# A change to a kernel

A Trainium2 kernel in raw Bass. Each change is traced through the code before it is run; then its result is given, and at the end why.

## The inputs

From the reference program:

~~~python
D_MODEL = 1024
BATCH = 1
SEQ = 512
DEPTH = 1
HEAD_DIM = 64
ATT_WIDTH = D_MODEL // 2
RWKV_WIDTH = D_MODEL - ATT_WIDTH
ATT_HEADS = ATT_WIDTH // HEAD_DIM
RWKV_HEADS = RWKV_WIDTH // HEAD_DIM
MIX_WIDTH = ATT_WIDTH + RWKV_WIDTH
DILATED_PATTERNS = ((128, 1), (512, 4), (2048, 16))
DECAY_LORA = 64
AAA_LORA = 64
GATE_LORA = 128
SHIFT_WIDTH = 3 * RWKV_WIDTH + DECAY_LORA + AAA_LORA + GATE_LORA
IN_WIDTH = 3 * ATT_WIDTH + SHIFT_WIDTH
PEER_N_KEYS = 128
PEER_N_EXPERTS = PEER_N_KEYS * PEER_N_KEYS
PEER_HEADS = 8
PEER_KEY_DIM = 256
PEER_TOPK = 16
PEER_TOKEN_BLOCK = 128
NORM_EPS = 1e-6
LNX_EPS = 64e-5
MASK_VALUE = -1e30
RET_W = 3 * D_MODEL // 8
RET_HEADS = RET_W // HEAD_DIM
HGRN_W = 3 * D_MODEL // 8
HGRN_HEADS = HGRN_W // HEAD_DIM
HGRN_DK = HEAD_DIM
GLA_W = D_MODEL // 4
GLA_HEADS = GLA_W // HEAD_DIM
GLA_DK = HEAD_DIM // 2
GLA_QK = GLA_HEADS * GLA_DK
GLA_GATE_RANK = 16
GLA_TAU = 16.0
D_MIX = RET_W + HGRN_W + GLA_W
CHUNK = 64
ROPE_BASE = 10000.0
def setup_inputs(seed=0):
    out = dict(first_inputs(seed))
    for name, value in second_inputs(seed + 1).items():
        if name != "x":
            out[name + "_2"] = value
    return out
def setup_inputs(seed=0):
    import zlib
    import numpy as np
    out = dict(_drawn_inputs(seed))
    spreads = {}
    factors = {'norm1_g': 4.017,
     'q_norm_g': 8.0,
     'k_norm_g': 8.0,
     'w_decay_up': 6.894,
     'k_k': 3.93,
     'k_a': 3.237,
     'lnx_g': 8.0,
     'lnx_b': 8.0,
     'norm2_g': 8.0,
     'peer_w_query': 3.061,
     'peer_sub_keys1': 3.006,
     'peer_sub_keys2': 3.229,
     'peer_u': 3.38,
     'peer_v': 3.004,
     'norm_mix_2': 5.812,
     'norm_ffn_2': 6.405,
     'ret_norm_2': 8.0,
     'hgrn_norm_2': 8.0,
     'gla_ba_2': 8.0,
     'gla_norm_2': 8.0,
     'router_group_b_2': 8.0,
     'router_expert_b_2': 34.868,
     'norm_final_2': 8.861}
    for name, (base, spread) in spreads.items():
        noise = np.random.default_rng([zlib.crc32(name.encode()), seed]).standard_normal(out[name].shape)
        drawn = base * np.exp(spread * noise) if base else spread * noise
        out[name] = jnp.asarray(drawn.astype(out[name].dtype))
    for name, factor in factors.items():
        out[name] = (out[name] * factor).astype(out[name].dtype)
    return out
~~~

## The kernel

This version passes the check below. Parts that the changes do not touch are left out, as marked.

~~~python
from contextlib import ExitStack
import math
import numpy as np
import concourse.bass as bass
from concourse import mybir
ALU = mybir.AluOpType
ACT = mybir.ActivationFunctionType
AX = mybir.AxisListType
F32 = mybir.dt.float32
I32 = mybir.dt.int32
U32 = mybir.dt.uint32
P = 128
S = 512
TT = S // P
D = 1024
KD = D // P
HD = 64
# ... lines 18 to 20 left out
N_EXPERTS, N_GROUPS, PER_GROUP, D_EXPERT = 32, 4, 8, 256
# ... lines 22 to 24 left out
MOE_RING = 3
# ... lines 26 to 37 left out
def constant_tables():
# ... lines 39 to 51 left out
    dist = np.abs(tq - t)
    count = sum(((dist % d == 0) & (dist <= w // 2)).astype(np.float32) for w, d in ((128, 1), (512, 4), (2048, 16)))
# ... lines 54 to 79 left out
class Core:
    def __init__(self, nc, dram, ctx):
        self.nc, self.dram, self.ctx = nc, dram, ctx
        self.names = {}
        self.bank = [ctx.enter_context(nc.psum_tensor(f"bank{i}", [P, S], F32)) for i in range(8)]
    def sb(self, name, shape, dt=F32, ctx=None):
        n = self.names[name] = self.names.get(name, 0) + 1
        name = name if n == 1 else f"{name}_{n}"
        return (ctx or self.ctx).enter_context(self.nc.sbuf_tensor(name, shape, dt))
    def sems(self, ctx, *names):
        found = [ctx.enter_context(self.nc.semaphore(n)) for n in names]
        self.clear(found)
        return found if len(found) > 1 else found[0]
# ... lines 93 to 95 left out
            def _(sp):
                for s in sems:
                    sp.sem_clear(s)
    def col(self, name, i=0, n=1):
        at = VEC_AT[name][0]
        return self.vec[:, at + i:at + i + n] if isinstance(i, int) else self.vec[:, bass.ds(i + at, n)]
# ... lines 102 to 114 left out
class WeightRing:
    def __init__(self, core, items):
        self.core, self.items, self.issued = core, items, 0
        self.slots = core.sb("weight_slots", [P, RING, KD * S])
        self.loaded = [core.ctx.enter_context(core.nc.semaphore(f"weight_loaded{i}")) for i in range(RING)]
# ... lines 120 to 136 left out
def stage_load(core):
    nc = core.nc
    core.x = core.sb("x", [P, KD, S])
    core.vec = core.sb("vec", [P, NVEC])
    core.ident = core.sb("ident", [P, P])
    core.ones = core.sb("ones", [P, P])
    core.headones = core.sb("headones", [P, P])
    core.cond = core.sb("cond", [P, 2 * KD])
    core.mod = core.sb("mod", [P, 12 * KD])
    core.gain = core.sb("gain", [P, 4 * KD])
    n_rows = -(-(MOE_TILES + MOE_RING) * MOE_T // P) * P
    core.dispatched = nc.dram_tensor("dispatched", (n_rows, D), F32, kind="Internal").ap()
    core.answered = nc.dram_tensor("answered", (MOE_TILES * MOE_T, D), F32, kind="Internal").ap()
    with ExitStack() as st:
        in_loaded = core.sems(st, "in_loaded")
        with nc.Block() as block:
            @block.sync
            def _(sp):
                sp.dma_start(core.vec[:, :], core.dram["vec"]).then_inc(in_loaded, 16)
                core.ring.load(sp, RING)
            @block.scalar
            def _(act):
                act.dma_start(core.x[:, :, :], core.dram["xT"].rearrange("(k p) t -> p k t", p=P)).then_inc(in_loaded, 16)
                act.dma_start(core.ident[:, :], core.dram["ident"]).then_inc(in_loaded, 16)
                act.dma_start(core.ones[:, :], core.dram["ones"]).then_inc(in_loaded, 16)
                act.dma_start(core.headones[:, :], core.dram["headones"]).then_inc(in_loaded, 16)
                act.wait_ge(in_loaded, 80)
                act.activation(core.cond[:, :], core.vec[:, 0:2 * KD], ACT.Silu)
def stage_modulation(core, b, first):
    nc, ring = core.nc, core.ring
    n_items = 12
    with ExitStack() as st:
        acc = core.sb("mod_acc", [P, 2, 2, S], ctx=st)
        weighed, summed, mod_added = core.sems(st, "weighed", "summed", "mod_added")
        out = core.bank[0]
        mod = core.mod[:, 48 * b:48 * b + 48]
        with nc.Block() as block:
            @block.sync
            def _(sp):
                ring.load(sp, first + n_items + RING)
            @block.tensor
            def _(pe):
                for i in range(n_items):
                    pe.wait_ge(ring.used, first + i + 1)
                    for f in range(4):
                        for odd in range(2):
                            mm = pe.matmul(out[:, 4 * i + f:4 * i + f + 1], acc[:, i % 2, odd, f * P:f * P + P],
                                           core.ones[:, 0:1], start=odd == 0, stop=odd == 1)
                    mm.then_inc(summed, 1)
            @block.vector
            def _(dve):
                for i in range(n_items):
                    ring.arrived(dve, first + i)
                    w = ring.view(first + i)
                    if i >= 2:
                        dve.wait_ge(summed, i - 1)
# ... lines 193 to 201 left out
                dve.wait_ge(summed, n_items)
                dve.tensor_tensor(mod, out[:, 0:48], core.col("ada_b" if b == 0 else "b_ada_2", 0, 48),
# ... lines 204 to 206 left out
                for j in range(2):
                    dve.scalar_tensor_tensor(out=core.gain[:, (2 * b + j) * KD:(2 * b + j + 1) * KD],
                                             in0=mod[:, 8 + 24 * j:16 + 24 * j], scalar=1.0, in1=core.col(g[j], 0, 8),
                                             op0=ALU.add, op1=ALU.mult)
def stage_norm(core, out, gain, shift):
    nc, x, total = core.nc, core.x, core.bank[0]
    with ExitStack() as st:
        rms = core.sb("rms", [P, S], ctx=st)
        squared, summed, rooted, scaled, shifted = core.sems(
            st, "squared", "summed", "rooted", "scaled", "shifted")
        with nc.Block() as block:
            @block.scalar
            def _(act):
                for k in range(KD):
                    act.activation(out[:, k, :], x[:, k, :], ACT.Square).then_inc(squared, 1)
                act.wait_ge(summed, 1)
                act.activation(rms[:, :], total[:, :], ACT.Sqrt, scale=1.0 / D, bias=1e-6).then_inc(rooted, 1)
                if shift is not None:
                    for k in range(KD):
                        act.wait_ge(scaled, k + 2)
                        act.activation(out[:, k, :], out[:, k, :], ACT.Identity, bias=shift[:, k:k + 1]).then_inc(shifted, 1)
            @block.tensor
            def _(pe):
                for k in range(KD):
                    pe.wait_ge(squared, k + 1)
                    mm = pe.matmul(total[:, :], core.ones[:, :], out[:, k, :], start=k == 0, stop=k == KD - 1)
                mm.then_inc(summed, 1)
            @block.vector
            def _(dve):
                dve.wait_ge(rooted, 1)
                dve.reciprocal(rms[:, :], rms[:, :]).then_inc(scaled, 1)
                dve.wait_ge(scaled, 1)
                for k in range(KD):
                    dve.scalar_tensor_tensor(out=out[:, k, :], in0=x[:, k, :], scalar=gain[:, k:k + 1], in1=rms[:, :],
                                             op0=ALU.mult, op1=ALU.mult).then_inc(scaled, 1)
def stage_project(core, first, plan, rhs, only_dve=False):
    nc, ring = core.nc, core.ring
    units = []
    for i, (kind, evac) in enumerate(plan):
        n = ring.items[first + i].shape[1]
# ... lines 247 to 253 left out
    with ExitStack() as st:
        bank_full, act_emptied, dve_emptied = core.sems(st, "bank_full", "act_emptied", "dve_emptied")
        def evacuate(eng, parity, emptied):
            for u, (_, kind, f, rows, width, evac) in enumerate(units):
                if only_dve and parity or not only_dve and u % 2 == parity:
                    eng.wait_ge(bank_full, u + 1)
                    evac(eng, core.bank[u % NB][0:rows, 0:width], f).then_inc(emptied, 1)
        with nc.Block() as block:
            @block.sync
            def _(sp):
                ring.load(sp, first + len(plan) + RING)
            @block.tensor
            def _(pe):
                for u, (i, kind, f, rows, width, _) in enumerate(units):
                    ring.arrived(pe, first + i)
# ... lines 269 to 273 left out
                    w = ring.view(first + i)
# ... lines 275 to 280 left out
                    mm.then_inc(bank_full, 1)
                    if u + 1 == len(units) or units[u + 1][0] != i:
                        pe.wait_ge(bank_full, u + 1)
                        pe.sem_inc(ring.used, 1)
            @block.scalar
            def _(act):
                evacuate(act, 0, act_emptied)
            @block.vector
            def _(dve):
                evacuate(dve, 1, dve_emptied)
def copy_to(dest):
    def evac(eng, psum, f):
        d = dest(f)
        if eng.engine == mybir.EngineType.Activation:
            return eng.activation(d, psum, ACT.Copy)
        return eng.tensor_copy(d, psum)
    return evac
def stage_attention(core, qk, v, att):
    nc = core.nc
    with ExitStack() as st:
# ... lines 301 to 311 stand in the diff
        top = core.sb("top", [P, 8], ctx=st)
# ... lines 313 to 322 stand in the diff
            def _(sp):
                sp.dma_start(dist[:, :, :], core.dram["dist"]).then_inc(tables, 16)
                sp.dma_start(count[:, :, :], core.dram["count"]).then_inc(tables, 16)
                sp.dma_start(slopes[:, :], core.dram["slopes"]).then_inc(tables, 16)
                rows = core.dispatched.rearrange("(n p) d -> p n d", p=P)
                for n in range(0, rows.shape[1], KD // 2):
# ... lines 329 to 338 stand in the diff
            core.clear(sems)
# ... lines 340 to 379 stand in the diff
                        pe.wait_ge(copied, 4 * h + 4)
# ... lines 381 to 437 stand in the diff
                sp.wait_ge(slots_filled, 16 * n_fills)
def inputs_to_dram(inputs):
    a = {k: np.asarray(v) for k, v in inputs.items()}
    cols = []
    for name, n in VEC_COLS:
        flat = a[name].reshape(-1)
        if name in ("q_norm_g", "k_norm_g"):
            flat = np.tile(flat, 2)
        cols.append(flat.reshape(n, P).T)
    rows = lambda name: a[name][0]
    dram = {"vec": np.concatenate(cols, 1), "xT": a["x"][0].T, "positions": a["positions_2"]}
    for name, src in (("ada_w", "ada_w"), ("ada_w2", "w_ada_2"), ("w_in", "w_in"), ("w_in2", "w_in_2"), ("w_out", "w_out"),
                      ("w_out2", "w_out_2"), ("w_query", "peer_w_query"), ("g_up", "g_up"), ("wa2", "gla_wa2_2")):
        dram[name] = rows(src)
# ... lines 452 to 464 left out
        core = Core(nc, dram, ctx)
# ... lines 466 to 468 left out
        core.ring = WeightRing(core, cuts(dram["ada_w"], [512] * 12) + cuts(dram["ada_w2"], [512] * 12)
                               + cuts(dram["w_in"], IN1) + cuts(dram["w_out"], [512] * 2)
                               + cuts(dram["w_query"], [512] * 4) + cuts(dram["w_in2"], IN2)
                               + cuts(dram["w_out2"], [512] * 2))
# ... lines 473 to 479 left out
        with nc.Block() as block:
            @block.sync
            def _(sp):
                for i in range(max(0, ring.issued - RING), ring.issued):
                    ring.arrived(sp, i)
def first_block(core, first):
    nc = core.nc
    mixed = core.mixed = core.sb("mixed", [P, KD, S])
    with ExitStack() as st:
        zr = core.sb("zr", [P, 14, S], ctx=st)
        with ExitStack() as s2:
            qk = core.sb("qk", [P, KD, S], ctx=s2)
            v = core.sb("v", [P, TT, S], ctx=s2)
            h = mixed
# ... lines 494 to 510 stand in the diff
                ring.load(sp, first + 4 + RING)
            @block.tensor
            def _(pe):
                for u in range(N):
                    ring.arrived(pe, first + u // 4)
                    if u >= 6:
                        pe.wait_ge(emptied, u - 5)
                    w = ring.view(first + u // 4)
                    for k in range(KD):
                        mm = pe.matmul(core.bank[u % 6][:, :], w[:, k, (u % 4) * P:(u % 4) * P + P], h[:, k, :],
                                       start=k == 0, stop=k == KD - 1)
                    mm.then_inc(bank_full, 1)
# ... lines 523 to 532 stand in the diff
            def _(dve):
# ... lines 534 to 540 stand in the diff
                                             in1=zr[:, u, 1:S], op0=ALU.mult, op1=ALU.add).then_inc(left, 1)
                    dve.wait_ge(left, u + 1)
                    dve.scalar_tensor_tensor(out=zr[:, u, 0:S - 1], in0=ps[:, 1:S], scalar=core.col("mu_next", u),
                                             in1=zr[:, u, 0:S - 1], op0=ALU.mult, op1=ALU.add).then_inc(emptied, 1)
def stage_rwkv(core, zr, mixed):
    nc = core.nc
    R, K, V = 0, 4, 8
    with ExitStack() as st:
        sig = core.sb("decay_sig", [P, 8, S], ctx=st)
        a = core.sb("a", [P, 8, S], ctx=st)
        kk = core.sb("kk", [P, 4, S], ctx=st)
        sel = core.sb("rwkv_cols", [P, 4, 6], ctx=st)
        restart = core.sb("restart", [P, S], ctx=st)
        stage_rwkv_inputs(core, zr, sig, a, kk, sel, restart)
        for rev in range(2):
            stage_rwkv_scan(core, zr, sig, a, kk, sel, restart, mixed, rev)
        stage_rwkv_output(core, zr, a, sel, mixed)
def stage_rwkv_inputs(core, zr, sig, a, kk, sel, restart):
    nc = core.nc
    with ExitStack() as st:
        lora = core.sb("lora", [P, 2 * S], ctx=st)
        low = core.sb("low", [HD, S], ctx=st)
        sq = core.sb("kk_sq", [P, 2, S], ctx=st)
        loaded, squashed, bank_full, emptied, made, squared, kk_full, clamped, rooted, inverted = core.sems(
            st, "lora_loaded", "squashed", "bank_full", "emptied", "kk_made", "squared", "kk_full", "clamped", "rooted", "inverted")
        UNITS = [(d, f, which) for d in range(2) for f in range(4) for which in range(2)]
        with nc.Block() as block:
            @block.sync
            def _(sp):
                sp.dma_start(lora[0:HD, :], core.dram["decay_up"]).then_inc(loaded, 16)
                sp.dma_start(lora[HD:P, :], core.dram["a_up"]).then_inc(loaded, 16)
                sp.dma_start(restart[:, :], core.dram["restart"]).then_inc(loaded, 16)
                sp.wait_ge(loaded, 48)
            @block.scalar
            def _(act):
                act.activation(low[:, :], zr[0:HD, 12, :], ACT.Tanh).then_inc(squashed, 1)
                for u, (d, f, which) in enumerate(UNITS):
                    act.wait_ge(bank_full, u + 1)
                    dest, bias = (sig, "w_decay0") if which == 0 else (a, "a_gate0")
                    act.activation(dest[:, 4 * d + f, :], core.bank[u % 6][:, :], ACT.Sigmoid,
                                   bias=core.col(bias, 4 * d + f)).then_inc(emptied, 1)
                for f in range(4):
                    act.wait_ge(made, f + 1)
                    if f >= 2:
                        act.wait_ge(inverted, 2 * f - 2)
                    act.activation(sq[:, f % 2, :], kk[:, f, :], ACT.Square).then_inc(squared, 1)
                    act.wait_ge(clamped, f + 1)
                    act.activation(sq[:, f % 2, :], sq[:, f % 2, :], ACT.Sqrt).then_inc(rooted, 1)
            @block.tensor
            def _(pe):
                pe.wait_ge(loaded, 48)
                pe.wait_ge(squashed, 1)
                for u, (d, f, which) in enumerate(UNITS):
                    if u >= 6:
                        pe.wait_ge(emptied, u - 5)
                    w = lora[HD * which:HD * which + HD, d * S + f * P:d * S + f * P + P]
                    rhs = low[:, :] if which == 0 else zr[HD:P, 12, :]
                    pe.matmul(core.bank[u % 6][:, :], w, rhs, start=True, stop=True).then_inc(bank_full, 1)
                for f in range(4):
                    pe.wait_ge(squared, f + 1)
                    pe.matmul(core.bank[6 + f % 2][:, :], core.headones[:, :], sq[:, f % 2, :], start=True, stop=True).then_inc(kk_full, 1)
            @block.vector
            def _(dve):
                for f in range(4):
                    dve.tensor_scalar(kk[:, f, :], zr[:, 4 + f, :], core.col("k_k", f), None, ALU.mult).then_inc(made, 1)
                for i, name in ((0, "k_a"), (3, "r_k"), (4, "lnx_g"), (5, "lnx_b")):
                    dve.tensor_copy(sel[:, :, i], core.col(name, 0, 4))
                dve.tensor_scalar(sel[:, :, 1], core.col("k_a", 0, 4), -1.0, 1.0, ALU.mult, ALU.add)
                dve.tensor_scalar(sel[:, :, 2], core.col("k_a", 0, 4), 0.5, None, ALU.mult)
                for f in range(4):
                    dve.wait_ge(kk_full, f + 1)
                    dve.tensor_scalar(sq[:, f % 2, :], core.bank[6 + f % 2][:, :], 1e-12, None, ALU.max).then_inc(clamped, 1)
                    dve.wait_ge(rooted, f + 1)
                    dve.reciprocal(sq[:, f % 2, :], sq[:, f % 2, :]).then_inc(inverted, 1)
                    dve.wait_ge(inverted, 2 * f + 1)
                    dve.tensor_tensor(kk[:, f, :], kk[:, f, :], sq[:, f % 2, :], ALU.mult).then_inc(inverted, 1)
def stage_rwkv_scan(core, zr, sig, a, kk, sel, restart, mixed, rev):
    nc, bank = core.nc, core.bank
# ... lines 619 to 622 left out
    with ExitStack() as st:
# ... lines 624 to 645 left out
        names = ("rwkv_tables", "summed", "raised", "v_staged", "ops_dve", "ops_pool", "turned", "turn_copied", "cols_staged",
                 "filled0", "filled1", "evac0", "evac1", "copied0", "copied1", "unit0", "unit1", "state0", "state1", "y_stored")
        sems = core.sems(st, *names)
        (tables, summed, raised, v_staged, ops_dve, ops_pool, turned, turn_copied, cols_staged,
         f0, f1, d0, d1, a0, a1, u0, u1, s0, s1, y_stored) = sems
        filled, evac, copied, unit, stated = [f0, f1], [d0, d1], [a0, a1], [u0, u1], [s0, s1]
# ... lines 652 to 661 left out
            def _(sp):
                sp.dma_start(masks[:, :, :], core.dram["rw_rev" if rev else "rw_fwd"]).then_inc(tables, 16)
                sp.wait_ge(tables, 16)
        with nc.Fori(0, 4) as f:
            core.clear(sems)
            row = lambda t, first: t[:, bass.ds(f + first, 1), :].rearrange("p a t -> p (a t)")
            with nc.Block() as block:
                @block.vector
                def _(dve):
                    dve.tensor_copy(cols[:, :], row(sel, 0)).then_inc(cols_staged, 1)
                    dve.tensor_tensor_scan(e1, restart[:, :], row(sig, 4 * rev), 0.0, ALU.mult, ALU.add).then_inc(summed, 1)
                    dve.wait_ge(summed, 1)
                    dve.tensor_copy(total[:, :], e1[:, P - 1:S:P]).then_inc(summed, 1)
                    dve.wait_ge(summed, 2)
                    dve.scalar_tensor_tensor(out=four(e1), in0=repeat(total[:, :], P), scalar=-0.5, in1=four(e1),
                                             op0=ALU.mult, op1=ALU.add).then_inc(summed, 1)
                    dve.wait_ge(summed, 3)
                    dve.tensor_tensor(e2, e1, row(sig, 4 * rev), ALU.subtract).then_inc(summed, 1)
                    dve.tensor_tensor(step[:, 0:TT - 1], total[:, 0:TT - 1], total[:, 1:TT], ALU.add).then_inc(summed, 1)
                    dve.wait_ge(cols_staged, 1)
                    dve.tensor_scalar(kappa, row(a, 4 * rev), cols[:, 0:1], cols[:, 1:2], ALU.mult, ALU.add).then_inc(summed, 1)
                    dve.wait_ge(summed, 6)
                    dve.tensor_tensor(kappa, kappa, row(zr, K), ALU.mult).then_inc(summed, 1)
                    dve.wait_ge(raised, 2)
                    dve.scalar_tensor_tensor(out=alpha, in0=row(kk, 0), scalar=-1.0, in1=p_prev, op0=ALU.mult, op1=ALU.mult).then_inc(ops_dve, 1)
                    dve.wait_ge(ops_pool, 1)
                    dve.wait_ge(raised, 3)
                    dve.tensor_tensor(beta, beta, p_inv, ALU.mult).then_inc(ops_dve, 1)
                    dve.wait_ge(summed, 7)
# ... lines 691 to 711 left out
                    for n, i in enumerate(order):
# ... lines 713 to 719 left out
                        for h in range(2):
                            r = slice(HD * h, HD * h + HD)
# ... lines 722 to 864 left out
def stage_rwkv_output(core, zr, a, sel, mixed):
    nc, bank = core.nc, core.bank
    with ExitStack() as st:
# ... lines 868 to 871 left out
        sq = core.sb("y_sq", [P, S], ctx=st)
        bonus = core.sb("bonus", [P, S], ctx=st)
        cols = core.sb("out_cols", [P, 6], ctx=st)
        sems = core.sems(st, "g_loaded", "cols_staged", "gate_staged", "y_summed", "centred", "squared", "sq_summed", "rooted",
                         "inverted", "normed", "rates", "weighed", "b_summed", "bonused", "added", "gated", "stored")
# ... lines 877 to 880 left out
            def _(sp):
                sp.dma_start(g_up[:, :], core.dram["g_up"]).then_inc(g_loaded, 16)
                sp.wait_ge(g_loaded, 16)
            @block.scalar
            def _(act):
                act.activation(gate_in[:, :], zr[:, 13, :], ACT.Sigmoid)
# ... lines 887 to 891 left out
                def _(pe):
                    pe.matmul(bank[0][:, :], core.headones[:, :], row(mixed, 4), start=True, stop=True).then_inc(y_summed, 1)
                    pe.wait_ge(gate_staged, 1)
                    pe.matmul(bank[3][:, :], g_w[:, :], gate_in[:, :], start=True, stop=True).then_inc(gated, 1)
                    pe.wait_ge(squared, 1)
                    pe.matmul(bank[1][:, :], core.headones[:, :], sq[:, :], start=True, stop=True).then_inc(sq_summed, 1)
                    pe.wait_ge(weighed, 4)
                    pe.matmul(bank[2][:, :], core.headones[:, :], bonus[:, :], start=True, stop=True).then_inc(b_summed, 1)
                @block.gpsimd
                def _(pool):
                    pool.tensor_tensor(bonus[:, :], row(a, 0), row(a, 4), ALU.add).then_inc(rates, 1)
                    pool.tensor_copy(g_w[:, :], g_up[:, bass.ds(f * P, P)]).then_inc(gate_staged, 1)
                @block.scalar
                def _(act):
                    act.wait_ge(centred, 1)
                    act.activation(sq[:, :], yc[:, :], ACT.Square).then_inc(squared, 1)
                    act.wait_ge(sq_summed, 1)
                    act.activation(sq[:, :], bank[1][:, :], ACT.Sqrt, scale=1.0 / HD, bias=64e-5).then_inc(rooted, 1)
# ... lines 910 to 962 left out
def stage_peer_scores(core, q, h2, sc, hN):
    nc, bank = core.nc, core.bank
    with ExitStack() as st:
        keys = core.sb("peer_keys", [P, 2 * N_KEYS], ctx=st)
        keys_loaded, bank_full, act_emptied, dve_emptied = core.sems(st, "keys_loaded", "bank_full", "act_emptied", "dve_emptied")
# ... lines 968 to 977 left out
            def _(sp):
                sp.dma_start(keys[:, :], core.dram["keys"]).then_inc(keys_loaded, 16)
                sp.wait_ge(keys_loaded, 16)
# ... lines 981 to 996 left out
            def _(act):
                for u in range(0, len(units), 2):
                    act.wait_ge(bank_full, u + 1)
                    act.activation(dest(units[u]), bank[u % 6][:, :], ACT.Copy).then_inc(act_emptied, 1)
            @block.vector
            def _(dve):
                for u in range(1, len(units), 2):
                    dve.wait_ge(bank_full, u + 1)
                    dve.tensor_copy(dest(units[u]), bank[u % 6][:, :]).then_inc(dve_emptied, 1)
def stage_peer_topk(core, sc, scratch, idx, gates):
# ... lines 1007 to 1009 left out
    with ExitStack() as st:
# ... lines 1011 to 1024 left out
        sems = core.sems(st, "iota_loaded", "row_staged", "topk_step", "shifted", "raised")
        iota_loaded, row_staged, topk_step, shifted, raised = sems
        with nc.Block() as block:
            @block.sync
            def _(sp):
                sp.dma_start(iota[:, :], core.dram["iota16"]).then_inc(iota_loaded, 16)
                sp.wait_ge(iota_loaded, 16)
        heads = lambda ap: ap.rearrange("p (h k) -> p h k", h=PEER_HEADS)
        with nc.Fori(0, TT) as i:
            core.clear(sems)
            with nc.Block() as block:
                @block.gpsimd
                def _(pool):
                    pool.tensor_copy(row[:, :, :].rearrange("p r n -> p (r n)"),
                                     sc[:, bass.ds(i, 1), :, :].rearrange("p a r n -> p (a r n)")).then_inc(row_staged, 1)
                @block.scalar
                def _(act):
                    act.wait_ge(shifted, 1)
                    act.activation(best[:, :, :], best[:, :, :], ACT.Exp).then_inc(raised, 1)
                @block.vector
                def _(dve):
# ... lines 1046 to 1068 left out
                    flat = pos[:, :, :].rearrange("p h k -> p (h k)")
# ... lines 1070 to 1091 left out
    nc, bank, x = core.nc, core.bank, core.x
# ... lines 1093 to 1206 left out
def flat(ap):
    return ap.rearrange("p a t -> p (a t)")
class HeadTail:
    NAMES = ("o_full", "o_copied", "o_squared", "o_summed", "o_rooted", "o_inverted", "o_scaled", "gate_raised", "o_stored")
    def __init__(self, core, st, scratch=None):
        self.core = core
        if scratch is None:
            scratch = core.sb("head_scratch", [P, 3, S], ctx=st)
        self.o, self.sq, self.gate = [scratch[:, i, :] for i in range(3)]
        self.gain = core.sb("head_gain", [P, 1], ctx=st)
        self.sems = core.sems(st, *self.NAMES)
# ... lines 1218 to 1246 left out
def stage_retention(core, zt, v, mixed):
    nc, bank = core.nc, core.bank
    with ExitStack() as st:
# ... lines 1250 to 1255 left out
        vs = core.sb("v_pair2", [P, TT, P], ctx=st)
        score = core.sb("ret_score", [P, 2, TT, S], ctx=st)
        stage_rotary(core, cos, sin, decay, rot)
        tail = HeadTail(core, st)
        sems = core.sems(st, "turned", "cos_done", "sin_done", "rotated", "v_staged", "scored", "decayed")
        turned, cos_done, sin_done, rotated, v_staged, scored, decayed = sems
        o_full = tail.sems[0]
        UNITS = [(h, j) for h in range(2) for j in range(TT)]
# ... lines 1264 to 1267 left out
                def _(pool):
                    for w in range(2):
                        pool.tensor_tensor(qr[:, w, :], flat(zt[:, bass.ds(i + 3 * w, 1), :]), cos[:, :], ALU.mult).then_inc(cos_done, 1)
                    pool.tensor_copy(vs[:, :, :], v[:, :, bass.ds(i * P, P)]).then_inc(v_staged, 1)
                @block.scalar
                def _(act):
                    tail.on_scalar(act, 0, bank[4:6], zt[:, bass.ds(i + 6, 1), :], core.col("ret_norm_2", i))
# ... lines 1275 to 1323 left out
            def _(sp):
                sp.dma_start(pos[:, :], core.dram["positions"].rearrange("a t -> (a t)").partition_broadcast(P)).then_inc(loaded, 16)
                sp.dma_start(freq[:, :], core.dram["inv_freq"]).then_inc(loaded, 16)
                sp.dma_start(decay[:, :, :], core.dram["ret_decay"]).then_inc(loaded, 16)
                sp.dma_start(rot[:, :], core.dram["rot"]).then_inc(loaded, 16)
                sp.wait_ge(loaded, 64)
# ... lines 1330 to 1344 left out
            def _(act):
                act.wait_ge(reduced, 1)
                act.activation(cos[:, :], cos[:, :], ACT.Sin).then_inc(done, 1)
                act.activation(sin[:, :], sin[:, :], ACT.Sin).then_inc(done, 1)
def stage_recurrence_inputs(core, zg, logs, keys):
    nc, bank = core.nc, core.bank
# ... lines 1351 to 1362 left out
            def _(sp):
                sp.dma_start(wa2[:, :], core.dram["wa2"]).then_inc(loaded, 16)
                sp.wait_ge(loaded, 16)
            @block.tensor
            def _(pe):
                pe.wait_ge(loaded, 16)
                pe.matmul(bank[0][:, :], wa2[:, :], zg[0:16, 13, :], start=True, stop=True).then_inc(u_full, 1)
# ... lines 1370 to 1416 left out
def stage_recurrence(core, turns, heads, source, values, gate, gain, mixed, base, scratch):
    nc, bank = core.nc, core.bank
# ... lines 1419 to 1421 left out
    with ExitStack() as st:
# ... lines 1423 to 1434 left out
        vs = core.sb("rec_v", [P, TT, heads * HD], ctx=st)
        score = core.sb("rec_score", [P, heads, TT, S], ctx=st)
# ... lines 1437 to 1439 left out
        sems = core.sems(st, *names)
# ... lines 1441 to 1445 left out
            def _(sp):
                sp.dma_start(halves[:, :, :], core.dram["halves"]).then_inc(tables, 16)
                sp.dma_start(restart[:, :], core.dram["restart"]).then_inc(tables, 16)
                sp.wait_ge(tables, 32)
        tl = lambda ap, i: ap[:, i * P:i * P + P]
        def turn(i):
# ... lines 1452 to 1589 left out
def stage_route(core, h, hN, place, weight, expert_row):
    nc, bank = core.nc, core.bank
    NR = N_GROUPS + N_EXPERTS
    with ExitStack() as st:
# ... lines 1594 to 1599 left out
        top = core.sb("group_top", [P, TT], ctx=st)
# ... lines 1601 to 1614 left out
        count = core.sb("expert_count", [P, N_EXPERTS], ctx=st)
# ... lines 1616 to 1622 left out
        loaded, scored, h_turned, h_copied, step_sem, g_shifted, g_raised, e_shifted, e_raised, chosen_done, ranked = core.sems(
# ... lines 1624 to 1628 left out
            def _(sp):
                sp.dma_start(w[:, :, :], core.dram["router_w"].rearrange("(k p) n -> p k n", p=P)).then_inc(loaded, 16)
                sp.dma_start(b[:, :], core.dram["router_b"].rearrange("a n -> (a n)").partition_broadcast(P)).then_inc(loaded, 16)
                sp.dma_start(iota[:, :], core.dram["iota16"]).then_inc(loaded, 16)
                sp.dma_start(earlier[:, :], core.dram["earlier"]).then_inc(loaded, 16)
                sp.dma_start(table[:, :], core.dram["dispatch"]).then_inc(loaded, 16)
                sp.wait_ge(loaded, 80)
# ... lines 1636 to 1747 left out
                def _(pool):
                    pool.tensor_copy(spot[:, :, :, 0], place[:, :, :]).then_inc(spotted, 1)
                    pool.wait_ge(spotted, 1)
                    for i in range(TT):
                        for j in range(2):
                            pool.indirect_dma_start(core.dispatched, bass.IndirectOffsetOnAxis(spot[:, i, j, :], 0),
                                                    hN[:, i, :], None).then_inc(dispatched, 16)
                    pool.wait_ge(dispatched, 2 * TT * 16)
        stage_experts(core, expert_row)
        stage_combine(core, place, weight)
def stage_experts(core, expert_row):
    nc, bank, T = core.nc, core.bank, MOE_T
# ... lines 1760 to 1762 left out
    with ExitStack() as st:
# ... lines 1764 to 1778 left out
        stored = [core.ctx.enter_context(nc.semaphore(f"tile_stored{s}")) for s in range(MOE_RING)]
# ... lines 1780 to 1782 left out
            def _(dve):
                dve.sem_inc(y_full, MOE_RING)
                dve.sem_inc(y_copied, 2)
                for s in range(MOE_RING):
                    dve.sem_inc(stored[s], 16)
        with nc.Block() as block:
# ... lines 1789 to 1814 left out
            def _(pe):
                def turn(s):
                    for k in range(KD):
                        mm = pe.transpose(turned_bank[k // HALF][:, (k % HALF) * T:(k % HALF + 1) * T], tokens[:, s, k * P:(k + 1) * P],
                                          core.ident[0:T, 0:T])
                    mm.then_inc(tile_turned, 1)
# ... lines 1821 to 1869 left out
    nc, bank, x = core.nc, core.bank, core.x
# ... lines 1871 to 1879 left out
            def _(pool):
                pool.tensor_copy(spot[:, :, :, 0], place[:, :, :]).then_inc(spotted, 1)
                pool.wait_ge(spotted, 1)
                for i in range(TT):
                    for j in range(2):
                        pool.indirect_dma_start(rows[:, i, j, :], None, core.answered,
                                                bass.IndirectOffsetOnAxis(spot[:, i, j, :], 0)).then_inc(arrived[i], 16)
# ... lines 1887 to 1911 left out
def stage_output(core, buf, out):
    nc = core.nc
    stage_norm(core, buf, core.col("norm_final_2", 0, 8), None)
    stored = core.sems(core.ctx, "stored")
    with nc.Block() as block:
        @block.sync
        def _(sp):
            sp.dma_start(out.rearrange("(k p) t -> p k t", p=P), buf[:, :, :]).then_inc(stored, 16)
            sp.wait_ge(stored, 16)
# ... lines 1921 to 1930 left out
~~~

## The check

Each version is built for the chip and then run in the instruction-level simulator with its race detector on. The run must end, and the outputs must be finite and agree with the reference within bounds. A version can fail by a data race, a semaphore race, a deadlock, NaN or inf, wrong values, a read of memory that it has not written, or a refusal by the build. The simulator fills memory that was never written with NaN and refuses most reads of bytes that still belong to an earlier tile.

## Change 1, to the kernel above

~~~diff
--- before.py
+++ after.py
@@ -301,11 +301,9 @@
         dist = core.sb("dist", [P, TT, S], ctx=st)
         count = core.sb("count", [P, TT, S], ctx=st)
         slopes = core.sb("slopes", [P, 8], ctx=st)
-        gains = core.sb("qk_gains", [P, 2], ctx=st)
-        sq = core.sb("qk_sq", [P, 2, S], ctx=st)
         qn = core.sb("qk_n", [P, 2, S], ctx=st)
         vs = core.sb("v_pair", [P, TT, P], ctx=st)
-        score = core.sb("score", [P, 2, S], ctx=st)
+        score = core.sb("score", [P, 4, S], ctx=st)
         prob = core.sb("prob", [P, 2, S], ctx=st)
         diag = core.sb("diag", [P, 2, P], ctx=st)
         slope = core.sb("slope", [P, 2], ctx=st)
@@ -313,10 +311,10 @@
         den = core.sb("den", [P, 8], ctx=st)
         probT = core.sb("probT", [P, 2, TT, S], ctx=st)
         tables, slots_filled = core.sems(st, "att_tables", "slots_filled")
-        names = ("squared", "summed", "rooted", "inverted", "normed", "v_staged", "scored", "biased", "topped",
+        names = ("qk_staged", "v_staged", "slope_staged", "scored", "biased", "topped",
                  "raised", "counted", "inverse", "scaled", "turned", "copied", "mixed", "stored")
         sems = core.sems(st, *names)
-        (squared, summed, rooted, inverted, normed, v_staged, scored, biased, topped, raised, counted, inverse,
+        (qk_staged, v_staged, slope_staged, scored, biased, topped, raised, counted, inverse,
          scaled, turned, copied, mixed, stored) = sems
         with nc.Block() as block:
             @block.sync
@@ -329,10 +327,6 @@
                     m = min(KD // 2, rows.shape[1] - n)
                     sp.dma_start(rows[:, n:n + m, :], core.x[:, 0:2 * m, :].rearrange("p k t -> p (k t)").rearrange("p (n d) -> p n d", d=D)).then_inc(slots_filled, 16)
                 sp.wait_ge(tables, 48)
-            @block.vector
-            def _(dve):
-                dve.tensor_scalar(gains[:, 0:1], core.col("q_norm_g"), HD ** -0.5, None, ALU.mult)
-                dve.tensor_copy(gains[:, 1:2], core.col("k_norm_g"))
         n_fills = -(-(core.dispatched.shape[0] // P) // (KD // 2))
         UNITS = [(h, i) for h in range(2) for i in range(TT)]
         with nc.Fori(0, 4) as pair:
@@ -340,40 +334,42 @@
             with nc.Block() as block:
                 @block.gpsimd
                 def _(pool):
+                    for j in range(2):
+                        pool.tensor_copy(qn[:, j, :], flat(qk[:, bass.ds(pair + 4 * j, 1), :])).then_inc(qk_staged, 1)
                     pool.tensor_copy(vs[:, :, :], v[:, :, bass.ds(pair * P, P)]).then_inc(v_staged, 1)
-                def copy_turned(act, u):
-                    h, i = UNITS[u]
-                    act.wait_ge(turned, u + 1)
-                    act.activation(probT[:, h, :, i * P:i * P + P],
-                                   core.bank[2 + u % 2][:, :].rearrange("p (j t) -> p j t", j=TT), ACT.Copy).then_inc(copied, 1)
                 @block.scalar
                 def _(act):
-                    for j in range(2):
-                        act.activation(sq[:, j, :], qk[:, bass.ds(4 * j + pair, 1), :], ACT.Square).then_inc(squared, 1)
-                    for j in range(2):
-                        act.wait_ge(summed, j + 1)
-                        act.activation(sq[:, j, :], core.bank[j][:, :], ACT.Sqrt, scale=1.0 / HD, bias=1e-6).then_inc(rooted, 1)
+                    def copy_turned(u):
+                        h, i = UNITS[u]
+                        act.wait_ge(turned, u + 1)
+                        act.activation(probT[:, h, :, i * P:i * P + P],
+                                       core.bank[4 + u % 2][:, :].rearrange("p (j t) -> p j t", j=TT), ACT.Copy).then_inc(copied, 1)
                     for u, (h, i) in enumerate(UNITS):
                         act.wait_ge(topped, u + 1)
-                        act.activation(score[:, u % 2, :], score[:, u % 2, :], ACT.Exp, bias=top[:, u:u + 1]).then_inc(raised, 1)
-                        if u >= 1:
-                            copy_turned(act, u - 1)
-                    copy_turned(act, 7)
+                        act.activation(score[:, u % 4, :], score[:, u % 4, :], ACT.Exp, bias=top[:, u:u + 1]).then_inc(raised, 1)
+                        if u >= 2:
+                            copy_turned(u - 2)
+                    copy_turned(6)
+                    copy_turned(7)
                     for h in range(2):
                         act.wait_ge(mixed, h + 1)
                         r = slice(HD * h, HD * h + HD)
-                        act.activation(att[r, bass.ds(pair, 1), :], core.bank[4 + h][r, :], ACT.Copy).then_inc(stored, 1)
+                        act.activation(att[r, bass.ds(pair, 1), :], core.bank[6 + h][r, :], ACT.Copy).then_inc(stored, 1)
                 @block.tensor
                 def _(pe):
-                    for j in range(2):
-                        pe.wait_ge(squared, j + 1)
-                        pe.matmul(core.bank[j][:, :], core.headones[:, :], sq[:, j, :], start=True, stop=True).then_inc(summed, 1)
+                    def scores(u):
+                        h, i = UNITS[u]
+                        if u >= 4:
+                            pe.wait_ge(biased, u - 3)
+                        r = slice(HD * h, HD * h + HD)
+                        pe.matmul(core.bank[u % 4][:, :], qn[r, 0, i * P:i * P + P], qn[r, 1, :],
+                                  start=True, stop=True).then_inc(scored, 1)
                     def turn(u):
                         pe.wait_ge(scaled, u + 1)
                         if u >= 2:
                             pe.wait_ge(copied, u - 1)
                         for j in range(TT):
-                            mm = pe.matmul(core.bank[2 + u % 2][:, j * P:j * P + P], prob[:, u % 2, j * P:j * P + P],
+                            mm = pe.matmul(core.bank[4 + u % 2][:, j * P:j * P + P], prob[:, u % 2, j * P:j * P + P],
                                            diag[:, u % 2, :], start=True, stop=True)
                         mm.then_inc(turned, 1)
                     def mix(h):
@@ -381,57 +377,49 @@
                         pe.wait_ge(v_staged, 1)
                         r = slice(HD * h, HD * h + HD)
                         for j in range(TT):
-                            mm = pe.matmul(core.bank[4 + h][r, :], vs[:, j, r], probT[:, h, j, :],
+                            mm = pe.matmul(core.bank[6 + h][r, :], vs[:, j, r], probT[:, h, j, :],
                                            start=j == 0, stop=j == TT - 1)
                         mm.then_inc(mixed, 1)
-                    pe.wait_ge(normed, 2)
-                    for u, (h, i) in enumerate(UNITS):
-                        if u >= 2:
-                            pe.wait_ge(biased, u - 1)
-                        r = slice(HD * h, HD * h + HD)
-                        pe.matmul(core.bank[u % 2][:, :], qn[r, 0, i * P:i * P + P], qn[r, 1, :],
-                                  start=True, stop=True).then_inc(scored, 1)
-                        if u >= 1:
-                            turn(u - 1)
+                    pe.wait_ge(qk_staged, 2)
+                    for u in range(3):
+                        scores(u)
+                    for u in range(8):
+                        if u + 3 < 8:
+                            scores(u + 3)
+                        turn(u)
                         if u == 5:
                             mix(0)
-                    turn(7)
                     mix(1)
                 @block.vector
                 def _(dve):
-                    dve.tensor_copy(slope[:, :], slopes[:, bass.ds(pair * 2, 2)]).then_inc(inverted, 1)
-                    for j in range(2):
-                        dve.wait_ge(rooted, j + 1)
-                        dve.reciprocal(sq[:, j, :], sq[:, j, :]).then_inc(inverted, 1)
-                        dve.wait_ge(inverted, j + 2)
-                        dve.scalar_tensor_tensor(out=qn[:, j, :], in0=qk[:, bass.ds(4 * j + pair, 1), :].rearrange("p a t -> p (a t)"),
-                                                 scalar=gains[:, j:j + 1], in1=sq[:, j, :],
-                                                 op0=ALU.mult, op1=ALU.mult).then_inc(normed, 1)
+                    dve.tensor_copy(slope[:, :], slopes[:, bass.ds(pair * 2, 2)]).then_inc(slope_staged, 1)
+                    dve.wait_ge(slope_staged, 1)
                     def bias_and_top(u):
                         h, i = UNITS[u]
                         dve.wait_ge(scored, u + 1)
-                        if u >= 2:
-                            dve.wait_ge(counted, u - 1)
-                        dve.scalar_tensor_tensor(out=score[:, u % 2, :], in0=dist[:, i, :], scalar=slope[:, h:h + 1],
-                                                 in1=core.bank[u % 2][:, :], op0=ALU.mult, op1=ALU.add).then_inc(biased, 1)
+                        if u >= 4:
+                            dve.wait_ge(counted, u - 3)
+                        dve.scalar_tensor_tensor(out=score[:, u % 4, :], in0=dist[:, i, :], scalar=slope[:, h:h + 1],
+                                                 in1=core.bank[u % 4][:, :], op0=ALU.mult, op1=ALU.add).then_inc(biased, 1)
                         dve.wait_ge(biased, u + 1)
-                        dve.tensor_reduce(top[:, u:u + 1], score[:, u % 2, :], AX.X, ALU.max, negate=True).then_inc(topped, 1)
+                        dve.tensor_reduce(top[:, u:u + 1], score[:, u % 4, :], AX.X, ALU.max, negate=True).then_inc(topped, 1)
                     def weigh(u):
                         h, i = UNITS[u]
                         dve.wait_ge(raised, u + 1)
                         if u >= 2:
                             dve.wait_ge(turned, u - 1)
-                        dve.scalar_tensor_tensor(out=prob[:, u % 2, :], in0=score[:, u % 2, :], scalar=1.0, in1=count[:, i, :],
+                        dve.scalar_tensor_tensor(out=prob[:, u % 2, :], in0=score[:, u % 4, :], scalar=1.0, in1=count[:, i, :],
                                                  op0=ALU.mult, op1=ALU.mult, accum_out=den[:, u:u + 1]).then_inc(counted, 1)
                         dve.wait_ge(counted, u + 1)
                         dve.reciprocal(den[:, u:u + 1], den[:, u:u + 1]).then_inc(inverse, 1)
                         dve.wait_ge(inverse, u + 1)
                         dve.tensor_scalar(diag[:, u % 2, :], core.ident[:, :], den[:, u:u + 1], None, ALU.mult).then_inc(scaled, 1)
+                    bias_and_top(0)
+                    bias_and_top(1)
                     for u in range(8):
-                        bias_and_top(u)
-                        if u >= 1:
-                            weigh(u - 1)
-                    weigh(7)
+                        if u + 2 < 8:
+                            bias_and_top(u + 2)
+                        weigh(u)
         with nc.Block() as block:
             @block.sync
             def _(sp):
@@ -494,17 +482,22 @@
             stage_norm(core, h, core.gain[:, 0:8], core.mod[:, 0:8])
             stage_project(core, first, [("T", [copy_to(lambda f: qk[:, f, :])] * 4), ("T", [copy_to(lambda f: qk[:, 4 + f, :])] * 4),
                                         ("N", copy_to(lambda t: v[:, t, :]))], h)
-            stage_shifted(core, first + 3, h, zr)
+            stage_shifted(core, first + 3, h, zr, qk)
             stage_attention(core, qk, v, mixed)
         stage_rwkv(core, zr, mixed)
     stage_residual(core, first + 7, mixed, core.mod[:, 16:24])
     stage_peer(core, first + 9, mixed)
-def stage_shifted(core, first, h, zr):
+def stage_shifted(core, first, h, zr, qk):
     nc, ring = core.nc, core.ring
     N = 14
     with ExitStack() as st:
         stay = core.sb("stay", [P, N], ctx=st)
-        stay_ready, bank_full, stayed, left, emptied = core.sems(st, "stay_ready", "bank_full", "stayed", "left", "emptied")
+        gains = core.sb("qk_gains", [P, 2], ctx=st)
+        sq = core.sb("qk_sq", [P, 2, S], ctx=st)
+        stay_ready, gains_ready, bank_full, stayed, left, emptied = core.sems(
+            st, "stay_ready", "gains_ready", "bank_full", "stayed", "left", "emptied")
+        squared, summed, rooted, inverted, normed = core.sems(st, "squared", "summed", "rooted", "inverted", "normed")
+        NQ = 8
         with nc.Block() as block:
             @block.sync
             def _(sp):
@@ -523,10 +516,28 @@
                     if u % 4 == 3 or u == N - 1:
                         pe.wait_ge(bank_full, u + 1)
                         pe.sem_inc(ring.used, 1)
+                    if u < NQ:
+                        pe.wait_ge(squared, u + 1)
+                        if u >= 2:
+                            pe.wait_ge(rooted, u - 1)
+                        pe.matmul(core.bank[6 + u % 2][:, :], core.headones[:, :], sq[:, u % 2, :], start=True, stop=True).then_inc(summed, 1)
             @block.scalar
             def _(act):
+                def square(j):
+                    if j >= 2:
+                        act.wait_ge(normed, j - 1)
+                    act.activation(sq[:, j % 2, :], qk[:, j, :], ACT.Square).then_inc(squared, 1)
+                def root(j):
+                    act.wait_ge(summed, j + 1)
+                    act.activation(sq[:, j % 2, :], core.bank[6 + j % 2][:, :], ACT.Sqrt, scale=1.0 / HD, bias=1e-6).then_inc(rooted, 1)
                 act.wait_ge(stay_ready, 2)
+                square(0)
+                square(1)
                 for u in range(N):
+                    if 1 <= u <= NQ:
+                        root(u - 1)
+                    if 2 <= u + 1 < NQ:
+                        square(u + 1)
                     act.wait_ge(bank_full, u + 1)
                     act.activation(zr[:, u, :], core.bank[u % 6][:, :], ACT.Copy, scale=stay[:, u:u + 1]).then_inc(stayed, 1)
             @block.vector
@@ -534,7 +545,18 @@
                 dve.tensor_tensor(stay[:, :], core.col("mu_prev", 0, N), core.col("mu_next", 0, N), ALU.add).then_inc(stay_ready, 1)
                 dve.wait_ge(stay_ready, 1)
                 dve.tensor_scalar(stay[:, :], stay[:, :], -1.0, 1.0, ALU.mult, ALU.add).then_inc(stay_ready, 1)
+                dve.tensor_scalar(gains[:, 0:1], core.col("q_norm_g"), HD ** -0.5, None, ALU.mult).then_inc(gains_ready, 1)
+                dve.tensor_copy(gains[:, 1:2], core.col("k_norm_g")).then_inc(gains_ready, 1)
+                dve.wait_ge(gains_ready, 2)
+                def normalise(j):
+                    dve.wait_ge(rooted, j + 1)
+                    dve.reciprocal(sq[:, j % 2, :], sq[:, j % 2, :]).then_inc(inverted, 1)
+                    dve.wait_ge(inverted, j + 1)
+                    dve.scalar_tensor_tensor(out=qk[:, j, :], in0=qk[:, j, :], scalar=gains[:, j // 4:j // 4 + 1], in1=sq[:, j % 2, :],
+                                             op0=ALU.mult, op1=ALU.mult).then_inc(normed, 1)
                 for u in range(N):
+                    if 1 <= u <= NQ:
+                        normalise(u - 1)
                     ps = core.bank[u % 6]
                     dve.wait_ge(stayed, u + 1)
                     dve.scalar_tensor_tensor(out=zr[:, u, 1:S], in0=ps[:, 0:S - 1], scalar=core.col("mu_prev", u),
~~~

### Trace

1. The diff, in order.
- Attention buffers: `gains` (8 B) and `sq` (4096 B) leave; `score` goes from 2 to 4 slots (+4096 B).
- Attention semaphores: `qk_staged` and `slope_staged` come in; `squared, summed, rooted, inverted, normed` leave.
- The DVE gains block leaves.
- Pool stages `qn[:, 0:2]` from `qk`.
- ACT: turned copies lag by two, from banks 4/5; outputs come from banks 6/7.
- PE: scores run three ahead in banks 0-3.
- DVE: bias and top run two ahead; `score` is indexed by `u % 4`.
- `stage_shifted` takes `qk`, adds `gains`, `sq`, six semaphores, PE matmuls into banks 6/7, ACT `square`/`root`, and DVE `normalise` in place on `qk[:, j]` for j = 0..7.

2. Space. Attention changes by -4096 - 8 + 4096 B per partition. `stage_shifted` holds `qk`, `v`, `zr` plus about 4 KiB, while attention holds the same three plus `dist`, `count` (8 KiB each), `probT` (16 KiB) and more, so the peak is not raised. PSUM uses the same eight banks.

3. Names. `flat(ap)` is a module-level function, resolved at call time, and no local of that name exists in `stage_attention`. `qk[:, bass.ds(pair + 4 * j, 1), :]` is [128,1,512], flattened to [128,512], matching `qn[:, j, :]`. The largest index is 3 + 4 = 7, inside KD = 8. Pool touches SBUF only.

4. Who writes `qk` first? `stage_project` fills `qk[:, 0:8]` in an earlier block. Then `stage_shifted` scales j = 0..3 with `gains[:, 0:1]` (q, HD ** -0.5) and j = 4..7 with `gains[:, 1:2]`. Attention copies `pair` as q and `pair + 4` as k. These are the removed formula's products. Both gains writes are followed by `dve.wait_ge(gains_ready, 2)` before the first use.

5. `sq` slots in `stage_shifted`, j = 0: `square(0)` makes squared 1; PE at u = 0 waits squared 1 and makes summed 1; `root(0)` waits summed 1, overwrites the slot and makes rooted 1; DVE waits rooted 1, inverts, waits inverted 1 and multiplies, giving normed 1. `square(2)` reuses slot 0 after `act.wait_ge(normed, 1)`. For j = 7, `square(7)` waits normed 6, which is `normalise(5)`, the slot's previous user. Each count has a single engine incrementing it.

6. In-place `qk[:, j]`: could DVE write while ACT squares it? Rooted j+1 follows summed j+1, which follows squared j+1, so that square is complete. Output and `in0` are the same elements in the same order.

7. Banks 6/7: PE at u = 2 rewrites bank 6 after `pe.wait_ge(rooted, 1)`; at u = 7, bank 7 after rooted 6, which is `root(5)`. The projection stays in banks 0-5 under `emptied`. No engine pair is left unordered on banks 6/7.

8. Is there a cycle in `stage_shifted`? ACT at u = 1 runs `root(0)` (summed 1, PE u = 0, needing only squared 1, issued before the loop), then `square(2)`, needing normed 1. DVE reaches `normalise(0)` after its own u = 0, which needs stayed 1, already issued by ACT at u = 0. Middle, u = 5: `root(4)` needs summed 5 from PE u = 4, whose squared 5 came from ACT u = 3; `square(6)` needs normed 5 from DVE u = 5, whose previous trip needs stayed 5, issued at ACT u = 4. Last, u = 8: `root(7)` and `normalise(7)` run and no square is due. PE at u = 6 waits emptied 1, long since given. For u = 8..13 the added waits on PE vanish. The order advances.

9. Attention PE and DVE start: PE waits qk_staged 2, then writes banks 0, 1, 2, and bank 3 in trip 0. `scores(4)` rewrites bank 0 after biased 1; `scores(7)` rewrites bank 3 after biased 4. DVE `bias_and_top(4)` writes slot 0 after counted 1, and `weigh(0)` is that slot's last reader; its raised 1 puts the exponential and, through topped, the reduce before it. `bias_and_top(7)` waits counted 4, `weigh(3)`. The four-deep reuse matches both distances.

10. `prob` and `diag` remain two-deep: `weigh(2)` waits turned 1. `turn(2)` rewrites bank 4 after copied 1, `copy_turned(0)`. `turn(7)` waits copied 6, `copy_turned(5)`, the reader of bank 5. These counts hold although the copies now lag by two.

11. Deadlock in attention? DVE trip 2 wants scored 5 from `scores(4)`, issued in PE trip 1 after `turn(0)`, needing scaled 1 from `weigh(0)`, done. `weigh(2)` wants turned 1 and raised 3; ACT reaches exponential 2 after topped 3, with no copy before it. `turn(2)` wants copied 1, issued right after exponential 2. Middle: `weigh(5)` wants raised 6, behind `copy_turned(2)`, which wants turned 3; `turn(2)` needs scaled 3, given earlier. PE trip 5 ends in `mix(0)`, waiting copied 4: `copy_turned(3)` follows exponential 5, whose topped 6 came in DVE trip 3, and turned 4 is past. Tail: DVE trips 6 and 7 need only raised 7, 8 and turned 5, 6; ACT ends with copies 6 and 7 on turned 7 and 8; `mix(1)` waits copied 8. All complete.

12. Removed waits. The old `inverted` wait also covered `slope`; now `dve.wait_ge(slope_staged, 1)` does. `normed` before the matmuls is replaced by qk_staged 2. `v_staged` remains. `mix(0)` reads `probT[:, 0]` while later copies write `probT[:, 1]`, so they are disjoint. Banks 6 and 7 are read after mixed 1 and 2.

13. Operands: `root` reads PSUM with fp32 output to SBUF; `normalise` reads two SBUF tensors starting at partition 0. `scores` row tiles change at u = 4, and the biased wait orders bank 0 between `scores(0)` and `scores(4)`, so the bank rule for different row tiles stated in the Trainium skill's "PSUM — Partial Sum Buffer" page is met there.

14. Weighing: no printed line leaves an unordered pair, an unfilled read or a cycle. The riskiest new access is the in-place write of `qk[:, j]` and the `sq` reuse across three engines, closed by `act.wait_ge(normed, j - 1)` and `dve.wait_ge(rooted, j + 1)`. The forecast is that it will pass; the residual risk lies in the left-out helper lines.

Verdict before the run: it passes the check (chance of passing: 90 in 100).

### Result

The version passed the check.

## Why change 1 passed

A near version deadlocked:

~~~text
DeadlockException: Deadlock detected!
simulate(): machine quiescent with 29 timeline(s) still parked — deadlock:
  core 0 I-1204: parked on SemWait { wait: SyncWait { sync_type: semaphore, id: 103, ant_name: Some("weight_used"), wait_mode: sem_ge_imm, wait_value: Some(28), wait_reg: None }, receive_overhead_ns: 0 }
  core 0 I-1245: parked on SemWait { wait: SyncWait { sync_type: semaphore, id: 125, ant_name: Some("squared"), wait_mode: sem_ge_imm, wait_value: Some(3), wait_reg: None }, receive_overhead_ns: 12 }
[cut]
~~~

From that version to this one:

~~~diff
--- before.py
+++ after.py
@@ -537,6 +537,6 @@
                     if 1 <= u <= NQ:
                         root(u - 1)
-                    if 3 <= u < NQ + 1:
-                        square(u - 1)
+                    if 2 <= u + 1 < NQ:
+                        square(u + 1)
                     act.wait_ge(bank_full, u + 1)
                     act.activation(zr[:, u, :], core.bank[u % 6][:, :], ACT.Copy, scale=stay[:, u:u + 1]).then_inc(stayed, 1)
~~~

The easiest place to break was the order of `square` and `root` on ACT in `stage_shifted`. PE, after projection u, executes `pe.wait_ge(squared, u + 1)` and only then issues the matmul that raises `summed`. ACT's `root(j)` waits `summed` j + 1, so `square(j)` must come earlier in ACT's program. The lines `if 2 <= u + 1 < NQ:` and `square(u + 1)` put `square(j)` in trip j - 1, two trips before `root(j)` in trip j + 1. `square(2)`, in trip 1, waits `normed` 1. DVE gives that in its own trip 1 from `rooted` 1, which ACT's `root(0)` has just raised.

The near version had `if 3 <= u < NQ + 1:` and `square(u - 1)`, which put `square(2)` in trip 3, behind `root(2)`. There `root(2)` waits `summed` 3, which needs PE's matmul, which needs `squared` 3. The message shows I-1245 parked on `squared` with wait value 3, the likely PE wait of that cycle. The `weight_used` wait for 28 is likely a weight load held up because PE stopped. The ACT wait on `summed` is not in the printed part of the message. The deciding rule comes from the code: an engine cannot wait for a count that depends on an instruction later in its own program.

The trace in hindsight. The forecast was right. Step 8 decided it: it placed `squared` 5 at ACT u = 3 and the matching `summed` 5 before `root(4)` at u = 5, the same spacing that the near version lost for `square(2)`. Step 14 names the reuse of `sq` and `qk` as the riskiest access, whereas the near version failed on the trip in which `square` is issued; step 8 had covered that. Step 14 also left a residual doubt about helper lines that are left out; the pass settles it for the simulator only. The attention pipeline of steps 9 to 12 ran to its end as counted. A run on a chip: not run.

To carry over. When a produce, reduce and consume chain is threaded into another loop on several in-order queues, write down the trip in which each engine issues its part for item j. Check that the producing instruction stands before the same engine's wait on a result derived from it.
